# A change to a kernel

A Trainium2 kernel in Tile. Each change is traced through the code before it is run; then its result is given, and at the end why.

## The inputs

From the reference program:

~~~python
D_MODEL = 1024
BATCH = 1
SEQ = 256
DEPTH = 2
N_MIXERS = 2
N_EVEN = (DEPTH + 1) // 2
N_ODD = DEPTH // 2
MLA_HEADS = 16
QK_NOPE = 64
QK_ROPE = 32
V_DIM = 64
Q_LORA = 384
KV_LORA = 256
MLA_IN = Q_LORA + KV_LORA + QK_ROPE
ROPE_THETA = 10000.0
Q_BLOCK = 128
NEG_INF = -1e30
S5_GROUP = 16
S5_GROUPS = D_MODEL // S5_GROUP
S5_STATE = 64
DT_MIN = 0.001
DT_MAX = 0.1
D_FF = 2816
N_EXPERTS = 8
TOP_K = 2
D_FF_EXPERT = 3584
EPS = 1e-6
kernel_name = "hybrid_mla_s5_moe_trunk"
~~~

The reference program's inputs, by name, type and shape:

~~~text
x: float32 [1, 256, 1024]
positions: int32 [1, 256]
mix_norm: float32 [2, 1024]
ffn_norm: float32 [2, 1024]
final_norm: float32 [1024]
mla_w_in: float32 [1, 1024, 672]
mla_q_norm: float32 [1, 384]
mla_w_uq: float32 [1, 384, 1536]
mla_kv_norm: float32 [1, 256]
mla_w_ukv: float32 [1, 256, 2048]
mla_w_o: float32 [1, 1024, 1024]
ffn_w_gate: float32 [1, 1024, 2816]
ffn_w_up: float32 [1, 1024, 2816]
ffn_w_down: float32 [1, 2816, 1024]
s5_w_in: float32 [1, 1024, 1024]
s5_lambda_re: float32 [1, 64, 64]
s5_lambda_im: float32 [1, 64, 64]
s5_log_dt: float32 [1, 64]
s5_b_re: float32 [1, 64, 64, 16]
s5_b_im: float32 [1, 64, 64, 16]
s5_c_re: float32 [1, 64, 16, 64]
s5_c_im: float32 [1, 64, 16, 64]
s5_d: float32 [1, 64, 16]
s5_w_glu: float32 [1, 1024, 2048]
moe_w_router: float32 [1, 1024, 8]
moe_w_gate: float32 [1, 8, 1024, 3584]
moe_w_up: float32 [1, 8, 1024, 3584]
moe_w_down: float32 [1, 8, 3584, 1024]
~~~

## The kernel

This version passes the check below. Parts that the changes do not touch are left out, as marked.

~~~python
import math
from contextlib import ExitStack
import numpy as np
import concourse.bass as bass
import concourse.tile as tile
from concourse import mybir
from concourse._compat import with_exitstack
F32 = mybir.dt.float32
F32R = mybir.dt.float32r
BF16 = mybir.dt.bfloat16
I32 = mybir.dt.int32
AF = mybir.ActivationFunctionType
ALU = mybir.AluOpType
AX = mybir.AxisListType
PSUM = bass.MemoryType.PSUM
P = 128
D = 1024
KB = D // P
TOK = 256
TB = TOK // P
EPS = 1e-6
HEADS = 16
NPAIR = HEADS // 2
QL, KVL, PE = 384, 256, 32
SCALE = 1.0 / math.sqrt(96.0)
DFF = 2816
NFB = DFF // P
CH = 8
NCK = TOK // CH
UNIT = 2048
RING, RING2, LOOK = 4, 7, 3
NE = 8
FF = 3584
NCH = FF // 512
MAGIC = 12582912.0
INV2PI = 0.15915494309189535
PI2_A = 6.28125
PI2_B = 0.0019350051879882812
PI2_C = 2.0 * math.pi - PI2_A - PI2_B
LOG2E = 1.4426950408889634
LN2_A = 0.693359375
LN2_B = math.log(2.0) - LN2_A
SAFE_PI = 3.1415925
C_ID, C_MASK, C_TRI, C_IOTA, C_INVF, C_E8, C_SGN = 0, 128, 256, 384, 512, 528, 536
C_N = 538
G_MIX0, G_FFN0, G_MIX1, G_FFN1, G_Q, G_KV, G_D = 0, 8, 16, 24, 32, 35, 37
G_N = 45
class Trunk:
    def __init__(self, ctx, tc, a, out):
        self.tc, self.nc, self.a, self.out = tc, tc.nc, a, out
        pool = lambda name, **k: ctx.enter_context(tc.tile_pool(name=name, **k))
# ... lines 52 to 56 left out
        self.sp = pool("sp", bufs=LOOK + 1)
# ... lines 58 to 60 left out
        self.ps = pool("ps", bufs=1, space=PSUM)
    def acc(self, name="acc"):
        return self.ps.tile([P, 512], F32, tag="acc", name=name, bufs=4)
    def gu(self, shape=(P, 512), name="gu"):
        return self.ps.tile(list(shape), F32, tag="gu", name=name, bufs=2)
    def tp(self, shape=(P, 512), name="tp"):
        return self.ps.tile(list(shape), F32, tag="tp", name=name, bufs=2)
    def plan(self):
        a = self.a
        P_ = self.parts = []
        uid = 0
        def unit(src, *parts):
            nonlocal uid
            uid += 1
            return [(uid, src, c0, c1) for c0, c1 in parts]
        two = ((0, 1024), (1024, 2048))
        for u in range(4):
# ... lines 78 to 90 left out
        for u in range(4):
            P_ += unit(a["s5_in"][u], *two)
        for u in range(8):
            P_ += unit(a["s5_glu"][u], *two)
        self.nmoe = len(P_)
        self.pos, self.ahead, self.units = 0, 0, {}
        self.queue = {}
    def plan_moe(self):
        a = self.a
        seq = [(e, c) for e in range(NE) for c in range(NCH)]
        u = 100000 * (1 + len(self.parts))
        for i in range(len(seq) + 1):
            for (j, lo, hi) in ((i, 0, 4), (i - 1, 4, 6)):
                if 0 <= j < len(seq):
                    for k in range(lo, hi):
                        u += 1
                        src = a["moe_w"][seq[j][0], seq[j][1], k]
                        self.parts += [(u, src, 0, 1024), (u, src, 1024, 2048)]
    def part(self):
        nc = self.nc
        while self.ahead < len(self.parts) and self.ahead <= self.pos + self.look:
            u, src, c0, c1 = self.parts[self.ahead]
            if u not in self.units:
                n = max(p[3] for p in self.parts[self.ahead:self.ahead + 8] if p[0] == u)
                t = self.rings[self.nunit % len(self.rings)].tile([P, UNIT], F32, tag="w", name="w")
                self.nunit += 1
                nc.sync.dma_start(t[:, :n], src)
                self.units[u] = t
            w = self.units[u]
            hi = self.sp.tile([P, 1024], F32R, tag="whi", name="whi")
            lo = self.sp.tile([P, 1024], F32R, tag="wlo", name="wlo")
            n = c1 - c0
            nc.scalar.copy(hi[:, :n], w[:, c0:c1])
            nc.vector.tensor_sub(lo[:, :n], w[:, c0:c1], hi[:, :n].bitcast(F32))
            self.queue[self.ahead] = hi, lo
            self.ahead += 1
        self.pos += 1
        return self.queue.pop(self.pos - 1)
    def mm3(self, out, lh, ll, rh, rl, first, last):
        mm = self.nc.tensor.matmul
        mm(out, lhsT=lh, rhs=rh, start=first, stop=False)
        mm(out, lhsT=lh, rhs=rl, start=False, stop=False)
        mm(out, lhsT=ll, rhs=rh, start=False, stop=last)
    def rsqrt(self, ss, scale, name, n=1):
        v = self.nc.vector
        t = lambda k, dt=F32: self.small.tile([P, n], dt, tag=f"rq{k}{n}", name=f"{name}{k}")
        ms, a, y, u = t("m"), t("a", I32), t("y"), t("u")
        v.tensor_scalar(ms, ss, scale, EPS, op0=ALU.mult, op1=ALU.add)
        v.tensor_scalar(a, ms.bitcast(I32), 1, None, op0=ALU.logical_shift_right)
        v.tensor_scalar(y.bitcast(I32), a, -1.0, float(0x5F3759DF), op0=ALU.mult, op1=ALU.add)
        for _ in range(3):
            if n == 1:
                v.tensor_scalar(u, y, y, ms, op0=ALU.mult, op1=ALU.mult)
            else:
                v.tensor_mul(u, y, y)
                v.tensor_mul(u, u, ms)
            v.tensor_scalar(u, u, -0.5, 1.5, op0=ALU.mult, op1=ALU.add)
            v.tensor_mul(y, y, u)
        return y
    def to_T(self, blocks, g, hi, lo):
        nc = self.nc
        nb = len(blocks[0])
        for b0 in range(0, nb, 2):
            m = min(2, nb - b0)
            pt = self.tp((P, 2, TOK), name="ptT")
            for i in range(m):
                for tb in range(TB):
                    nc.tensor.transpose(pt[:, i, tb * P:(tb + 1) * P], blocks[tb][b0 + i], self.ident)
            for i in range(m):
                fb = b0 + i
                gc = self.prm[:, g + fb:g + fb + 1]
                nc.scalar.activation(hi[:, fb, :], pt[:, i, :], AF.Copy, scale=gc)
                nc.vector.scalar_tensor_tensor(lo[:, fb, :], pt[:, i, :], gc, hi[:, fb, :].bitcast(F32),
                                               op0=ALU.mult, op1=ALU.subtract)
    def xT(self, name):
        hi = self.act.tile([P, KB, TOK], F32R, tag="xh", name=name + "h")
        lo = self.act.tile([P, KB, TOK], F32R, tag="xl", name=name + "l")
        return hi, lo
    def norm(self, h, g, name):
        nc = self.nc
        xn = []
        for tb in range(TB):
            ss = self.small.tile([P, 1], F32, tag="ss", name=name + "ss")
            src = h[tb] if isinstance(h, list) else h[:, tb, :]
            x = self.tmp.tile([P, D], F32, tag="xn", name=name + "xn")
            nc.scalar.activation(x, src, AF.Square, accum_out=ss)
            r = self.rsqrt(ss, 1.0 / D, name)
            nc.vector.tensor_scalar(x, src, r, None, op0=ALU.mult)
            xn.append(x)
        hi, lo = self.xT(name)
        self.to_T([[xn[tb][:, i * P:(i + 1) * P] for i in range(KB)] for tb in range(TB)], g, hi, lo)
        return hi, lo, xn
    def sincos(self, pool, ang, out_c, out_s, shape, tag):
        v = self.nc.vector
        for out, off, add in ((out_c, 0.25, math.pi / 2), (out_s, 0.0, 0.0)):
            k = pool.tile(shape, F32, tag=tag + "k", name=tag + "k")
            r = pool.tile(shape, F32, tag=tag + "r", name=tag + "r")
# ... lines 188 to 193 left out
            if add:
                v.tensor_scalar(r, r, add, None, op0=ALU.add)
            v.tensor_scalar(r, r, SAFE_PI, -SAFE_PI, op0=ALU.min, op1=ALU.max)
            self.nc.scalar.activation(out, r, AF.Sin)
    def exp(self, pool, out, x, shape, tag):
        v = self.nc.vector
        n = lambda i, dt=F32: pool.tile(shape, dt, tag=f"{tag}{i}", name=f"{tag}{i}")
        r, k, q = n("r"), n("k"), n("q")
        v.tensor_scalar(r, x, 88.0, -87.0, op0=ALU.min, op1=ALU.max)
        v.tensor_scalar(k, r, LOG2E, None, op0=ALU.mult)
        v.tensor_scalar(k, k, MAGIC, None, op0=ALU.add)
        v.tensor_scalar(k, k, MAGIC, None, op0=ALU.subtract)
        v.tensor_scalar(k, k, -126.0, None, op0=ALU.max)
        v.scalar_tensor_tensor(r, k, -LN2_A, r, op0=ALU.mult, op1=ALU.add)
        v.scalar_tensor_tensor(r, k, -LN2_B, r, op0=ALU.mult, op1=ALU.add)
        v.tensor_scalar(q, r, 1.0 / 40320.0, None, op0=ALU.mult)
        for i in range(7, 0, -1):
            v.scalar_tensor_tensor(q, q, 1.0 / math.factorial(i), r, op0=ALU.add, op1=ALU.mult)
        e = n("i", I32)
        v.tensor_scalar(e, k, 8388608.0, 127.0 * 8388608.0, op0=ALU.mult, op1=ALU.add)
        v.scalar_tensor_tensor(out, q, 1.0, e.bitcast(F32), op0=ALU.add, op1=ALU.mult)
    def consts(self):
        nc, c, a = self.nc, self.const, self.a
        self.cst = c.tile([P, C_N], F32, name="cst")
        nc.sync.dma_start(self.cst, a["cst"])
        self.prm = c.tile([P, G_N], F32, name="prm")
        nc.sync.dma_start(self.prm, a["prm"])
        self.ident = self.cst[:, C_ID:C_ID + P]
        self.identb = c.tile([P, P], BF16, name="identb")
        nc.vector.tensor_copy(self.identb, self.ident)
        self.maskb = c.tile([P, P], BF16, name="maskb")
        nc.vector.tensor_copy(self.maskb, self.cst[:, C_MASK:C_MASK + P])
    def rope_tables(self):
        nc, c = self.nc, self.const
        pos = c.tile([P, TB], I32, name="pos")
        nc.sync.dma_start(pos, self.a["pos"])
        posf = c.tile([P, TB], F32, name="posf")
        nc.vector.tensor_copy(posf, pos)
        ang = c.tile([P, TB, 16], F32, name="ang")
        for tb in range(TB):
            nc.vector.tensor_scalar(ang[:, tb, :], self.cst[:, C_INVF:C_INVF + 16], posf[:, tb:tb + 1], None, op0=ALU.mult)
        self.cos = c.tile([P, TB, 16], F32, name="cos")
        self.sin = c.tile([P, TB, 16], F32, name="sin")
        self.sincos(self.small, ang, self.cos, self.sin, [P, TB, 16], "rp")
    def rope(self, m, src, nh, cos, sin, outs):
        nc = self.nc
        A = m.tile([P, nh, 2, 16], F32, tag=f"ra{nh}", name="ra")
        B = m.tile([P, nh, 2, 16], F32, tag=f"rb{nh}", name="rb")
        s3 = src.rearrange("p (n f) -> p n f", f=16)
        bc = lambda t: t[:, None, :].to_broadcast([P, 2 * nh, 16])
        nc.vector.tensor_tensor(A.rearrange("p n t f -> p (n t) f"), s3, bc(cos), op=ALU.mult)
        nc.vector.tensor_tensor(B.rearrange("p n t f -> p (n t) f"), s3, bc(sin), op=ALU.mult)
        for o in outs:
            nc.vector.tensor_tensor(o[:, :, 0, :], A[:, :, 0, :], B[:, :, 1, :], op=ALU.subtract)
            nc.vector.tensor_tensor(o[:, :, 1, :], A[:, :, 1, :], B[:, :, 0, :], op=ALU.add)
    def mla(self):
        with self.tc.tile_pool(name="mla", bufs=1, reuse_waits="tile") as m:
            with self.tc.tile_pool(name="mlat", bufs=1, reuse_waits="tile") as t:
                st = self.mla_proj(m, t)
            with self.tc.tile_pool(name="mlap", bufs=1, reuse_waits="tile") as t:
                return self.mla_attend(m, t, *st)
    def mla_proj(self, m, t):
        nc, a = self.nc, self.a
        x = [t.tile([P, D], F32, tag=f"x{i}", name="x0") for i in range(TB)]
        for tb in range(TB):
            nc.sync.dma_start(x[tb], a["xn"][:, tb])
        self.consts()
        self.rope_tables()
        xh, xl, _ = self.norm(x, G_MIX0, "n0")
        pj = [[self.acc("pj") for _ in range(2)] for _ in range(TB)]
        cols = ((0, 384), (384, 672))
        for kb in range(KB):
            wh, wl = self.part()
            for tb in range(TB):
                ts = slice(tb * P, (tb + 1) * P)
                for i, (c0, c1) in enumerate(cols):
                    self.mm3(pj[tb][i][:, :c1 - c0], xh[:, kb, ts], xl[:, kb, ts], wh[:, c0:c1], wl[:, c0:c1],
                             kb == 0, kb == KB - 1)
        cq, raw = [], []
        for tb in range(TB):
            q = t.tile([P, QL], F32, tag="cq", name="cq", bufs=2)
            k = t.tile([P, KVL + PE], F32, tag="ckv", name="ckv", bufs=2)
            nc.vector.tensor_copy(q, pj[tb][0][:, :QL])
            nc.scalar.copy(k, pj[tb][1][:, :KVL + PE])
            cq.append([q[:, i * P:(i + 1) * P] for i in range(3)])
            raw.append((q, k))
        cqh = t.tile([P, 3, TOK], F32R, name="cqh")
        cql = t.tile([P, 3, TOK], F32R, name="cql")
        self.to_T(cq, G_Q, cqh, cql)
        ss = self.small.tile([P, 2 * TB], F32, tag="ss2", name="ss2")
        jk = t.tile([P, QL], F32, tag="jk", name="jk", bufs=1)
# ... lines 285 to 288 left out
        sq = m.tile([P, TB], F32, name="sq")
        nc.vector.tensor_scalar(sq, r[:, 0:TB], SCALE, None, op0=ALU.mult)
        ckv, kpe = [], []
        for tb, (q, k) in enumerate(raw):
            nc.vector.tensor_scalar(k[:, :KVL], k[:, :KVL], r[:, TB + tb:TB + tb + 1], None, op0=ALU.mult)
            ckv.append([k[:, i * P:(i + 1) * P] for i in range(2)])
            kp = t.tile([P, 4, 2, 16], F32, tag="kp", name="kp", bufs=2)
# ... lines 296 to 298 left out
        qnh = m.tile([P, NPAIR, TOK], F32R, name="qnh")
        qnl = m.tile([P, NPAIR, TOK], F32R, name="qnl")
        qph = m.tile([P, 4, TOK], F32R, name="qph")
        qpl = m.tile([P, 4, TOK], F32R, name="qpl")
        pn = [self.acc("pqn") for _ in range(4)]
        pq = [self.gu(name="pqp") for _ in range(TB)]
        for kb in range(3):
            wh, wl = self.part()
            for pr in range(NPAIR):
                s = slice(pr * P, (pr + 1) * P)
                self.mm3(pn[pr // 2][:, (pr % 2) * TOK:(pr % 2 + 1) * TOK], wh[:, s], wl[:, s],
                         cqh[:, kb, :], cql[:, kb, :], kb == 0 and pr % 2 == 0, kb == 2 and pr % 2 == 1)
            wh, wl = self.part()
            for tb in range(TB):
                ts = slice(tb * P, (tb + 1) * P)
                self.mm3(pq[tb], cqh[:, kb, ts], cql[:, kb, ts], wh[:, :512], wl[:, :512], kb == 0, kb == 2)
        kvh = t.tile([P, 2, TOK], F32R, name="kvh")
        kvl = t.tile([P, 2, TOK], F32R, name="kvl")
        self.to_T(ckv, G_KV, kvh, kvl)
        kph = m.tile([P, TOK], F32R, name="kph")
        kpl = m.tile([P, TOK], F32R, name="kpl")
        pt = self.tp(name="kpT")
        for tb in range(TB):
            nc.tensor.transpose(pt[:, tb * P:(tb + 1) * P], kpe[tb], self.ident)
        nc.scalar.copy(kph, pt[:, :TOK])
        nc.vector.tensor_sub(kpl, pt[:, :TOK], kph.bitcast(F32))
        qp = []
        for tb in range(TB):
            o = t.tile([P, HEADS, 2, 16], F32, tag="qp", name="qp", bufs=2)
            self.rope(t, pq[tb], HEADS, self.cos[:, tb, :], self.sin[:, tb, :], [o])
            qp.append(o.rearrange("p h t f -> p (h t f)"))
        for pr in range(0, NPAIR, 2):
            pk = pn[pr // 2].rearrange("p (a t) -> p a t", a=2)
            nc.scalar.copy(qnh[:, pr:pr + 2, :], pk)
            nc.vector.tensor_sub(qnl[:, pr:pr + 2, :], pk, qnh[:, pr:pr + 2, :].bitcast(F32))
        knh = m.tile([P, NPAIR, TOK], F32R, name="knh")
        knl = m.tile([P, NPAIR, TOK], F32R, name="knl")
        vh = m.tile([P, TB, NPAIR, 3, 64], F32R, name="vh")
        vl = m.tile([P, TB, NPAIR, 3, 64], F32R, name="vl")
        for z in (vh, vl):
            nc.gpsimd.memset(z[:, :, :, 1, :].bitcast(F32), 0.0)
        wkv = [self.part() for _ in range(2)]
        for pr in range(0, NPAIR, 2):
            pk = self.gu((P, 2, TOK), name="pk")
            for i in range(2):
                s = slice((pr + i) * P, (pr + i + 1) * P)
                for kb in range(2):
                    wh, wl = wkv[kb]
                    self.mm3(pk[:, i, :], wh[:, s], wl[:, s], kvh[:, kb, :], kvl[:, kb, :], kb == 0, kb == 1)
            nc.scalar.copy(knh[:, pr:pr + 2, :], pk)
            nc.vector.tensor_sub(knl[:, pr:pr + 2, :], pk, knh[:, pr:pr + 2, :].bitcast(F32))
        for b in range(0, 4, 2):
            pt = self.tp((P, 2, TOK), name="qpT")
            for i in range(2):
                for tb in range(TB):
                    nc.tensor.transpose(pt[:, i, tb * P:(tb + 1) * P], qp[tb][:, (b + i) * P:(b + i + 1) * P], self.ident)
            nc.scalar.copy(qph[:, b:b + 2, :], pt)
            nc.vector.tensor_sub(qpl[:, b:b + 2, :], pt, qph[:, b:b + 2, :].bitcast(F32))
        wkv = [self.part() for _ in range(2)]
        for tb in range(TB):
            ts = slice(tb * P, (tb + 1) * P)
            for n in range(2):
                pv = self.acc("pv")
                s = slice(n * 512, (n + 1) * 512)
                for kb in range(2):
                    wh, wl = wkv[kb]
                    self.mm3(pv, kvh[:, kb, ts], kvl[:, kb, ts], wh[:, s], wl[:, s], kb == 0, kb == 1)
                src = pv.rearrange("p (n t f) -> p n t f", t=2, f=64)
                dh = vh[:, tb, 4 * n:4 * n + 4, 0:3:2, :]
                dl = vl[:, tb, 4 * n:4 * n + 4, 0:3:2, :]
                nc.scalar.copy(dh, src)
                nc.vector.tensor_tensor(dl, src, dh.bitcast(F32), op=ALU.subtract)
        return sq, qnh, qnl, qph, qpl, knh, knl, kph, kpl, vh, vl
    def mla_attend(self, m, t, sq, qnh, qnl, qph, qpl, knh, knl, kph, kpl, vh, vl):
        nc, a = self.nc, self.a
        h1 = self.act.tile([P, TB, D], F32, name="h1")
        nc.sync.dma_start(h1, a["xp"])
        oh, ol = self.xT("oT")
        def scores(hd):
            S = self.gu(name="S") if hd % 4 < 2 else self.acc("S")
            r, pr = 64 * (hd % 2), hd // 2
            e, pb = 32 * (hd % 4), hd // 4
            for qb in range(TB):
                out = S[:, qb * TOK:(qb + 1) * TOK]
                qs = slice(qb * P, (qb + 1) * P)
                self.mm3(out, qnh[r:r + 64, pr, qs], qnl[r:r + 64, pr, qs], knh[r:r + 64, pr, :], knl[r:r + 64, pr, :], True, False)
                self.mm3(out, qph[e:e + 32, pb, qs], qpl[e:e + 32, pb, qs], kph[e:e + 32, :], kpl[e:e + 32, :], False, False)
                nc.tensor.matmul(out[:, qb * P:(qb + 1) * P], lhsT=self.identb, rhs=self.maskb, start=False, stop=True)
            nm = self.small.tile([P, 2], F32, tag="nm", name="nm", bufs=4)
            rs = self.small.tile([P, 2], F32, tag="rsum", name="rsum", bufs=4)
            rr = self.small.tile([P, 2], F32, tag="rr", name="rr", bufs=4)
            p = t.tile([P, 3 * P], F32, tag="p", name="p", bufs=4)
            for qb, (s0, s1, c0, c1) in enumerate(((0, P, 0, P), (TOK, 2 * TOK, P, 3 * P))):
                nc.vector.tensor_reduce(nm[:, qb:qb + 1], S[:, s0:s1], op=ALU.max, axis=AX.X, negate=True)
            nc.vector.tensor_mul(nm, nm, sq)
            for qb, (s0, s1, c0, c1) in enumerate(((0, P, 0, P), (TOK, 2 * TOK, P, 3 * P))):
                nc.scalar.activation(p[:, c0:c1], S[:, s0:s1], AF.Exp, bias=nm[:, qb:qb + 1], scale=sq[:, qb:qb + 1],
                                     accum_out=rs[:, qb:qb + 1])
            nc.vector.reciprocal(rr, rs)
            for qb, (c0, c1) in enumerate(((0, P), (P, 3 * P))):
                nc.vector.tensor_scalar(p[:, c0:c1], p[:, c0:c1], rr[:, qb:qb + 1], None, op0=ALU.mult)
            return p
        def p_T(p):
            pt = self.tp(name="pT")
            for i in range(3):
                nc.tensor.transpose(pt[:, i * P:(i + 1) * P], p[:, i * P:(i + 1) * P], self.ident)
            th = t.tile([P, 3 * P], F32R, tag="pth", name="pth", bufs=4)
            tl = t.tile([P, 3 * P], F32R, tag="ptl", name="ptl", bufs=4)
            nc.scalar.copy(th, pt[:, :3 * P])
            nc.vector.tensor_sub(tl, pt[:, :3 * P], th.bitcast(F32))
            return th, tl
        def pv(pr, pts):
            o = self.acc("oT")[:, :TOK]
            mm = nc.tensor.matmul
            n = 0
            for s, (th, tl) in enumerate(pts):
                for kb in range(TB):
                    vs = [z[:, kb, pr].rearrange("p t f -> p (t f)")[:, 64 * s:64 * s + P] for z in (vh, vl)]
                    if kb == 0:
                        os, cs = slice(0, TOK), (slice(0, 2 * P),)
                    else:
                        os, cs = slice(P, TOK), (slice(2 * P, 3 * P),)
                    self.mm3(o[:, os], vs[0], vs[1], th[:, cs[0]], tl[:, cs[0]], n == 0, n == 3)
                    n += 1
            src = o.rearrange("p (c j) -> p j c", j=CH)
            dh = oh[:, pr, :].rearrange("p (j c) -> p j c", j=CH)
            dl = ol[:, pr, :].rearrange("p (j c) -> p j c", j=CH)
            nc.scalar.copy(dh, src)
            nc.vector.tensor_tensor(dl, src, dh.bitcast(F32), op=ALU.subtract)
        po = {}
        def wo_part(n, pr):
            if pr == 0:
                po[n] = [self.acc("po") for _ in range(TB)]
            if pr % 2 == 0:
                self.wo = self.part()
            wh, wl = self.wo
            s = slice((pr % 2) * 512, (pr % 2 + 1) * 512)
# ... lines 436 to 444 left out
        for pr in range(NPAIR + 1):
            if pr + 1 < NPAIR:
                sc[pr + 1] = [scores(2 * pr + 2), scores(2 * pr + 3)]
            if 0 <= pr - 1 < NPAIR:
                pv(pr - 1, pts.pop(pr - 1))
            if pr < NPAIR:
                pts[pr] = [p_T(p) for p in sc.pop(pr)]
        for n in range(2):
            for pr in range(NPAIR):
                wo_part(n, pr)
        return h1
    def ffn(self, h, f, side):
        nc, a = self.nc, self.a
        xh, xl, _ = self.norm(h, G_FFN0, "n1")
        po = [[self.acc("fo") for _ in range(2)] for _ in range(TB)]
        hT = {}
        down = {}
        def gate_up(fb):
            pg = self.gu((P, 2, TOK), name="pg")
            for hf in range(2):
                wh, wl = self.part()
                for k in range(4):
                    kb = hf * 4 + k
                    for g in range(2):
                        s = slice(k * TOK + g * P, k * TOK + (g + 1) * P)
                        self.mm3(pg[:, g, :], wh[:, s], wl[:, s], xh[:, kb, :], xl[:, kb, :], kb == 0 and g == 0, kb == KB - 1 and g == 1)
            sl = f.tile([P, TOK], F32, tag="sl", name="sl", bufs=2)
            nc.scalar.activation(sl, pg[:, 0, :], AF.Silu)
            nc.vector.tensor_mul(sl, sl, pg[:, 1, :])
            th = f.tile([P, TOK], F32R, tag="th", name="th", bufs=3)
            tl = f.tile([P, TOK], F32R, tag="tl", name="tl", bufs=3)
            nc.scalar.copy(th, sl)
            nc.vector.tensor_sub(tl, sl, th.bitcast(F32))
            hT[fb] = th, tl
        def down_part(fb):
            wh, wl = self.part()
            th, tl = hT.pop(fb)
            for tb in range(TB):
                ts = slice(tb * P, (tb + 1) * P)
                for n in range(2):
                    s = slice(n * 512, (n + 1) * 512)
                    self.mm3(po[tb][n], th[:, ts], tl[:, ts], wh[:, s], wl[:, s], fb == 0, fb == NFB - 1)
# ... lines 487 to 496 left out
    def cmul(self, pool, outs, x, y, shape, tag):
        v = self.nc.vector
        t = [pool.tile(shape, F32, tag=f"{tag}{i}", name=f"{tag}{i}") for i in range(2)]
        v.tensor_tensor(t[0], x[0], y[0], op=ALU.mult)
        v.tensor_tensor(t[1], x[1], y[1], op=ALU.mult)
        v.tensor_tensor(outs[0], t[0], t[1], op=ALU.subtract)
        t = [pool.tile(shape, F32, tag=f"{tag}{i}", name=f"{tag}{i}") for i in range(2)]
        v.tensor_tensor(t[0], x[0], y[1], op=ALU.mult)
        v.tensor_tensor(t[1], x[1], y[0], op=ALU.mult)
        v.tensor_tensor(outs[1], t[0], t[1], op=ALU.add)
    def s5_tables(self, m, t):
        nc, a, v = self.nc, self.a, self.nc.vector
        G = 64
        inp = t.tile([P, 3, G], F32, name="s5p")
        nc.gpsimd.dma_start(inp, a["s5p"])
        sgn = self.cst[:, C_SGN + 1:C_SGN + 2]
        n = lambda nm: t.tile([P, G], F32, tag="z_" + nm, name="z_" + nm)
        lr, li, dt, th, mag = inp[:, 0], n("li"), n("dt"), n("th"), n("mag")
# ... lines 515 to 522 left out
        self.pr = m.tile([P, 9, G], F32, name="pr")
        self.pi = m.tile([P, 9, G], F32, name="pi")
        self.m8 = m.tile([P, G], F32, name="m8")
        pr, pi = self.pr, self.pi
        nc.gpsimd.memset(pr[:, 0, :], 1.0)
        nc.gpsimd.memset(pi[:, 0, :], 0.0)
        v.tensor_mul(pr[:, 1, :], mag, cs)
        v.tensor_mul(pi[:, 1, :], mag, sn)
# ... lines 531 to 540 left out
        g = t.tile([P, 2, G], F32, name="gri")
# ... lines 542 to 546 left out
        for i, (x, y, op) in enumerate(((lr, li, ALU.add), (li, lr, ALU.subtract))):
            if i == 0:
                v.tensor_mul(u1, am, lr)
                v.tensor_mul(u2, pi[:, 1, :], li)
                v.tensor_add(u1, u1, u2)
            else:
                v.tensor_mul(u1, pi[:, 1, :], lr)
                v.tensor_mul(u2, am, li)
                v.tensor_sub(u1, u1, u2)
            v.tensor_mul(g[:, i, :], u1, den)
        H = (t.tile([P, 8, G], F32, name="Hr"), t.tile([P, 8, G], F32, name="Hi"))
        gb = [g[:, i:i + 1, :].to_broadcast([P, 8, G]) for i in range(2)]
        self.Bt = m.tile([P, 2, G], F32, name="Bt")
# ... lines 560 to 562 left out
        E = m.tile([P, G, NCK], F32, name="E")
        F = m.tile([P, G, NCK], F32, name="F")
        self.E, self.F = E, F
        nc.gpsimd.memset(E[:, :, 0], 1.0)
        nc.gpsimd.memset(F[:, :, 0], 0.0)
        r = [(cs, sn)]
        for i in range(7):
            q = (t.tile([P, G], F32, tag="rc", name="rc", bufs=2), t.tile([P, G], F32, tag="rs", name="rs", bufs=2))
            self.cmul(t, q, r[-1], r[-1], [P, G], "rq")
            r.append(q)
            if i >= 2:
                k = 1 << (i - 2)
                if k == 1:
                    v.tensor_copy(E[:, :, 1], q[0])
                    v.tensor_copy(F[:, :, 1], q[1])
                else:
                    h = max(1, k // 2)
                    for c0 in range(0, k, h):
                        qb = [z[:, :, None].to_broadcast([P, G, h]) for z in q]
                        sl = slice(c0, c0 + h)
                        so = slice(k + c0, k + c0 + h)
                        self.cmul(t, (E[:, :, so], F[:, :, so]), (E[:, :, sl], F[:, :, sl]), qb, [P, G, h], "EF")
                        yield
        self.M = m.tile([P, G, P], F32, name="M")
        for b in range(8):
            gs = slice(b * 8, b * 8 + 8)
            B = t.tile([P, 2, 8, 16], F32, tag="Bb", name="Bb", bufs=2)
            nc.gpsimd.dma_start(B, a["s5b"][b])
            mt = [t.tile([P, 8, 8, 16], F32, tag=f"mt{i}", name=f"mt{i}") for i in range(2)]
            for i in range(2):
# ... lines 593 to 602 left out
    def s5(self, h, m, t):
# ... lines 604 to 606 left out
        xh, xl, _ = self.norm(h, G_MIX1, "n2")
        uT = t.tile([P, KB, TOK], F32, name="uT")
# ... lines 609 to 617 left out
        CP, T, U, W = {}, {}, {}, {}
        def tables(b):
            gs = slice(b * 8, b * 8 + 8)
            bc = t.tile([P, 4, 8, 16], F32, tag="bc", name="bc", bufs=2)
# ... lines 622 to 624 left out
            cp = t.tile([P, 8, 9, 16], F32, tag="cp", name="cp", bufs=2)
            ct = t.tile([P, 8, 9, 16], F32, tag="t16", name="ct", bufs=2)
# ... lines 627 to 630 left out
            bt = [t.tile([P, 8, 16], F32, tag=f"bt{i}", name=f"bt{i}") for i in range(2)]
# ... lines 632 to 634 left out
            kk = t.tile([16, 8, P], F32, tag="t16", name="kk", bufs=2)
            tt = t.tile([P, 8, P], F32, tag="tt", name="tt", bufs=2)
# ... lines 637 to 646 left out
            m8 = t.tile([P, 8, NCK], F32, tag="m8b", name="m8b", bufs=2)
# ... lines 648 to 650 left out
        def rot(src, E, F, name):
            t1 = t.tile([P, 8 * NCK], F32, tag="t1", name=name + "1", bufs=2)
            t2 = t.tile([P, 8 * NCK], F32, tag="t2", name=name + "2", bufs=2)
            v.tensor_tensor(t1, src, E, op=ALU.mult)
            v.tensor_tensor(t2[0:64], src[64:P], F[64:P], op=ALU.mult)
            v.tensor_tensor(t2[64:P], src[0:64], F[0:64], op=ALU.mult)
            return t1, t2
        def stateful(b):
            gs = slice(b * 8, b * 8 + 8)
            X = t.tile([NCK, 8, 8, 16], F32, tag="t16", name="X", bufs=2)
# ... lines 661 to 669 left out
            u = t.tile([P, 8, NCK], F32, tag="U", name="U", bufs=2)
            nc.scalar.copy(u, pu)
            S = self.tp((P, 8, NCK), name="pS")
# ... lines 673 to 675 left out
            E, F = fl(self.E[:, gs, :]), fl(self.F[:, gs, :])
            t1, t2 = rot(fl(S), E, F, "ri")
            v.tensor_tensor(t1, t1, t2, op=ALU.add)
            z = t.tile([P, 8 * NCK], F32, tag="z", name="z", bufs=1)
            v.tensor_tensor_scan(z, fl(T[b][1]), t1, 0.0, op0=ALU.mult, op1=ALU.add)
            t1, t2 = rot(z, E, F, "ro")
            w = t.tile([P, 8, NCK], F32, tag="W", name="W", bufs=2)
# ... lines 683 to 686 left out
        def output(b):
            u, w, cp, tt = U.pop(b), W.pop(b), CP.pop(b), T.pop(b)[0]
            y = t.tile([NCK, 8, 8, 16], F32, tag="t16", name="Y", bufs=2)
            for q in range(2):
                py = self.tp((NCK, 4, P), name="py")
                for i in range(4):
                    g = q * 4 + i
                    mm(py[:, i, :], lhsT=u[:, g, :], rhs=tt[:, g, :], start=True, stop=False)
                    mm(py[:, i, :], lhsT=w[:, g, :], rhs=cp[:, g, 1:9, :].rearrange("p d h -> p (d h)"), start=False, stop=True)
                nc.scalar.copy(y[:, :, q * 4:q * 4 + 4, :], py.rearrange("c g (j h) -> c j g h", j=8))
            yt = self.tp((P, 8, NCK), name="yT")
            for j in range(8):
                nc.tensor.transpose(yt[:, j, :], y[:, j].rearrange("c g h -> c (g h)"), self.ident[0:NCK, 0:NCK])
            yd = t.tile([P, TOK], F32, tag="yd", name="yd", bufs=2)
            v.scalar_tensor_tensor(yd, uT[:, b, :], self.prm[:, G_D + b:G_D + b + 1], yt.rearrange("p j c -> p (j c)"),
                                   op0=ALU.mult, op1=ALU.add)
            nc.scalar.activation(yd, yd, AF.Gelu_apprx_tanh)
            nc.scalar.copy(gh[:, b, :], yd)
            v.tensor_sub(gl[:, b, :], yd, gh[:, b, :].bitcast(F32))
        pz = {}
        def glu(nh, b):
            if b == 0:
                pz[nh] = [[self.acc("pz") for _ in range(2)] for _ in range(TB)]
            wh, wl = self.part()
            for tb in range(TB):
                ts = slice(tb * P, (tb + 1) * P)
                for i in range(2):
                    s = slice(i * 512, (i + 1) * 512)
                    self.mm3(pz[nh][tb][i], gh[:, b, ts], gl[:, b, ts], wh[:, s], wl[:, s], b == 0, b == KB - 1)
        def glu_out(nh):
            for tb in range(TB):
                sg = self.tmp.tile([P, 512], F32, tag="xn", name="sg")
                nc.scalar.activation(sg, pz[nh][tb][1], AF.Sigmoid)
                v.tensor_mul(sg, sg, pz[nh][tb][0])
                hs = h[:, tb, nh * 512:(nh + 1) * 512]
                v.tensor_add(hs, hs, sg)
# ... lines 723 to 733 left out
        def rest():
            for b in range(8):
                glu(1, b)
            glu_out(1)
        return rest
    def route(self, h, m):
        nc, a, v = self.nc, self.a, self.nc.vector
        mm = nc.tensor.matmul
        one = lambda shape, nm, dt=F32: m.tile(shape, dt, name=nm)
        wr = one([P, KB * NE], "wr")
        nc.sync.dma_start(wr, a["wr"])
        gN = one([P, D], "gN")
        nc.sync.dma_start(gN, a["gN"].to_broadcast([P, D]))
        wrh, wrl = one([P, KB * NE], "wrh", F32R), one([P, KB * NE], "wrl", F32R)
        nc.scalar.copy(wrh, wr)
        v.tensor_sub(wrl, wr, wrh.bitcast(F32))
        xh, xl, xn = self.norm(h, G_FFN1, "n3")
        lg = one([P, TB, NE], "lg")
        for tb in range(TB):
            ts = slice(tb * P, (tb + 1) * P)
            pl = self.tp((P, NE), name="plg")
            for kb in range(KB):
                s = slice(kb * NE, (kb + 1) * NE)
                self.mm3(pl, xh[:, kb, ts], xl[:, kb, ts], wrh[:, s], wrl[:, s], kb == 0, kb == KB - 1)
            v.tensor_copy(lg[:, tb, :], pl)
        self.xnh = self.act.tile([P, TB, D], F32R, tag="xh", name="xnh")
        self.xnl = self.act.tile([P, TB, D], F32R, tag="xl", name="xnl")
        for tb in range(TB):
            v.tensor_mul(xn[tb], xn[tb], gN)
            nc.scalar.copy(self.xnh[:, tb, :], xn[tb])
            v.tensor_sub(self.xnl[:, tb, :], xn[tb], self.xnh[:, tb, :].bitcast(F32))
        self.comb = one([P, TB, NE], "comb")
        mask = one([P, TB, NE], "mask")
        e8 = self.cst[:, C_E8:C_E8 + NE]
        for tb in range(TB):
            mx = one([P, 8], f"mx{tb}")
            ix = one([P, 8], f"ix{tb}", mybir.dt.uint32)
            fx = one([P, 8], f"fx{tb}")
            v.max(out=mx, in_=lg[:, tb, :])
            v.max_index(out=ix, in_max=mx, in_values=lg[:, tb, :])
            v.tensor_copy(fx, ix)
# ... lines 775 to 790 left out
        tri = one([P, P], "tri", BF16)
        v.tensor_copy(tri, self.cst[:, C_TRI:C_TRI + P])
        pp = self.tp((P, 3, NE), name="ppos")
        mm(pp[:, 0, :], lhsT=tri, rhs=mb[:, 0, :], start=True, stop=True)
        mm(pp[:, 1, :], lhsT=ones, rhs=mb[:, 0, :], start=True, stop=False)
        mm(pp[:, 1, :], lhsT=tri, rhs=mb[:, 1, :], start=False, stop=True)
        mm(pp[:, 2, :], lhsT=ones, rhs=mb[:, 0, :], start=True, stop=False)
        mm(pp[:, 2, :], lhsT=ones, rhs=mb[:, 1, :], start=False, stop=True)
        self.slot = one([P, 2, TB, NE], "slot")
        v.tensor_tensor(self.slot[:, 0], pp[:, 0:2, :], mask, op=ALU.mult)
# ... lines 801 to 803 left out
        cnt = one([P, 1], "cnt")
        v.tensor_reduce(cnt, pp[:, 2, :], op=ALU.max, axis=AX.X)
        self.cnt = one([P, 1], "cnti", I32)
        v.tensor_copy(self.cnt, cnt)
    def experts(self, h, m, half):
# ... lines 809 to 811 left out
        def gather(e):
            S = m.tile([P, TB, P], F32R, tag="S", name="S", bufs=2)
            for tb in range(TB):
                v.tensor_scalar(S[:, tb, :], self.cst[:, C_IOTA:C_IOTA + P], self.slot[:, half, tb, e:e + 1], None, op0=ALU.is_equal)
            gh = m.tile([P, KB, P], F32R, tag="gh", name="gh", bufs=2)
            gl = m.tile([P, KB, P], F32R, tag="gl", name="gl", bufs=2)
            for q in range(2):
# ... lines 819 to 826 left out
                qs = slice(q * 4, q * 4 + 4)
                nc.scalar.copy(gh[:, qs, :], pt)
                v.tensor_sub(gl[:, qs, :], pt, gh[:, qs, :].bitcast(F32))
            pt = self.tp((P, TOK), name="pST")
            for tb in range(TB):
                nc.tensor.transpose(pt[:, tb * P:(tb + 1) * P], S[:, tb, :].bitcast(F32), self.ident)
            ST = m.tile([P, TOK], F32R, tag="ST", name="ST", bufs=2)
            nc.scalar.copy(ST, pt)
            gath[e] = gh, gl, ST
        def up(e, c, prev):
            gh, gl, _ = gath[e]
            pg, pu = self.acc("pg"), self.acc("pu")
            for kb in range(KB):
                wh, wl = self.part()
                for i, o in enumerate((pg, pu)):
                    s = slice(i * 512, (i + 1) * 512)
# ... lines 843 to 845 left out
            sl = m.tile([P, 512], F32, tag="sl", name="sl", bufs=2)
# ... lines 847 to 849 left out
        def turn(e, c):
            sl = hT.pop((e, c))
            pt = self.tp((P, 4, P), name="phT")
            for i in range(4):
                nc.tensor.transpose(pt[:, i, :], sl[:, i * P:(i + 1) * P], self.ident)
            th = m.tile([P, 4, P], F32R, tag="th", name="th", bufs=2)
            tl = m.tile([P, 4, P], F32R, tag="tl", name="tl", bufs=2)
            nc.scalar.copy(th, pt)
            v.tensor_sub(tl, pt, th.bitcast(F32))
            hT[e, c] = th, tl
        def down(e, c):
            th, tl = hT.pop((e, c))
            if c == 0:
                y[e] = [self.gu(name="py") for _ in range(2)]
            for fb in range(4):
                wh, wl = self.part()
                for n in range(2):
                    s = slice(n * 512, (n + 1) * 512)
                    self.mm3(y[e][n], th[:, fb, :], tl[:, fb, :], wh[:, s], wl[:, s],
                             c == 0 and fb == 0, c == NCH - 1 and fb == 3)
        def scatter(e):
            ST = gath.pop(e)[2]
            yh = m.tile([P, D], F32R, tag="yh", name="yh")
            yl = m.tile([P, D], F32R, tag="yl", name="yl")
            for n in range(2):
                s = slice(n * 512, (n + 1) * 512)
                nc.scalar.copy(yh[:, s], y[e][n])
                v.tensor_sub(yl[:, s], y[e][n], yh[:, s].bitcast(F32))
            for n in range(2):
                s = slice(n * 512, (n + 1) * 512)
                for tb in range(TB):
                    ts = slice(tb * P, (tb + 1) * P)
                    ps = self.tp(name="psc")
                    mm(ps, lhsT=ST[:, ts], rhs=yh[:, s], start=True, stop=False)
                    mm(ps, lhsT=ST[:, ts], rhs=yl[:, s], start=False, stop=True)
                    v.scalar_tensor_tensor(h[:, tb, s], ps, self.comb[:, tb, e:e + 1], h[:, tb, s], op0=ALU.mult, op1=ALU.add)
        seq = [(e, c) for e in range(NE) for c in range(NCH)]
        gather(0)
        for i, (e, c) in enumerate(seq):
            up(e, c, seq[i - 1] if i else None)
            if i:
                down(*seq[i - 1])
# ... lines 892 to 898 left out
    def moe(self, h, m):
        self.route(h, m)
        self.experts(h, m, 0)
        n = self.nc.values_load(self.cnt[0:1, 0:1], min_val=0, max_val=TOK)
        with self.tc.If(n > P):
            self.plan_moe()
            self.experts(h, m, 1)
    def final(self, h, m):
        nc, v = self.nc, self.nc.vector
        gF = m.tile([P, D], F32, name="gF")
        nc.sync.dma_start(gF, self.a["gF"].to_broadcast([P, D]))
        dst = self.out.rearrange("(c j) d -> j c d", j=CH)
        for tb in range(TB):
            ss = self.small.tile([P, 1], F32, tag="ss", name="fss")
            x = self.tmp.tile([P, D], F32, tag="xn", name="fx")
            nc.scalar.activation(x, h[:, tb, :], AF.Square, accum_out=ss)
            r = self.rsqrt(ss, 1.0 / D, "nf")
            v.scalar_tensor_tensor(x, h[:, tb, :], r, gF, op0=ALU.mult, op1=ALU.mult)
            for j in range(4):
                q = (nc.sync, nc.scalar)[j % 2]
                q.dma_start(dst[tb * 4 + j], x[j * NCK:(j + 1) * NCK, :])
@with_exitstack
def trunk_kernel(ctx: ExitStack, tc: tile.TileContext, a, out, stage=9):
    nc = tc.nc
    t = Trunk(ctx, tc, a, out)
    h = t.mla()
    if stage == 1:
        nc.sync.dma_start(out.rearrange("(b p) d -> p b d", p=P), h)
        return
    with tc.tile_pool(name="s5m", bufs=1, reuse_waits="tile") as sm:
        with tc.tile_pool(name="ffn", bufs=1, reuse_waits="tile") as f:
            side = t.s5_tables(sm, f)
            t.ffn(h, f, side)
            for _ in side:
                pass
        if stage == 2:
            nc.sync.dma_start(out.rearrange("(b p) d -> p b d", p=P), h)
            return
        with tc.tile_pool(name="s5t", bufs=1, reuse_waits="tile") as f:
            rest = t.s5(h, sm, f)
    with tc.tile_pool(name="moe", bufs=1, reuse_waits="tile") as m, \
            tc.tile_pool(name="ring2", bufs=RING2, reuse_waits="tile") as r2:
        t.rings = t.rings + [r2] * RING2
        t.nunit = 0
        t.plan_moe()
        rest()
        if stage == 3:
            nc.sync.dma_start(out.rearrange("(b p) d -> p b d", p=P), h)
            return
        t.moe(h, m)
        t.final(h, m)
def pack(inputs):
# ... lines 951 to 956 left out
    o["xp"] = tok(x.reshape(NCK, CH, D).transpose(1, 0, 2).reshape(TOK, D))
    o["pos"] = c(f("positions").reshape(TB, P).T)
    cst = np.zeros((P, C_N), np.float32)
    i = np.arange(P)
    cst[:, C_ID:C_ID + P] = np.eye(P)
    cst[:, C_MASK:C_MASK + P] = np.where(i[None, :] > i[:, None], -1e30, 0.0)
    cst[:, C_TRI:C_TRI + P] = i[:, None] < i[None, :]
    cst[:, C_IOTA:C_IOTA + P] = i[None, :]
    cst[:, C_INVF:C_INVF + 16] = (np.float32(10000.0) ** (-np.arange(0, 32, 2, dtype=np.float32) / np.float32(32))).astype(np.float32)
    cst[:, C_E8:C_E8 + 8] = np.arange(8)
    cst[:, C_SGN] = np.where(i < 64, 1.0, -1.0)
    cst[:, C_SGN + 1] = np.where(i < 64, -1.0, 1.0)
    o["cst"] = cst
    col = lambda v: v.reshape(-1, P).T
    o["prm"] = c(np.concatenate([col(f("mix_norm")[0]), col(f("ffn_norm")[0]), col(f("mix_norm")[1]), col(f("ffn_norm")[1]),
# ... lines 972 to 978 left out
    gu = np.stack([f("ffn_w_gate")[0], f("ffn_w_up")[0]], axis=1).reshape(KB, P, 2, NFB, P)
# ... lines 980 to 999 left out
    o["moe_w"] = w
    return o
def kernel(**inputs):
    import concourse.bacc as _bacc
# ... lines 1004 to 1007 left out
    for name, v in pack(inputs).items():
        arrays[f"in_{name}"] = v
        args[name] = nc.dram_tensor(f"in_{name}", v.shape, mybir.dt.from_np(v.dtype), kind="ExternalInput").ap()
    out = nc.dram_tensor("out_0", (TOK, D), F32, kind="ExternalOutput").ap()
    with _tile.TileContext(nc) as tc:
        trunk_kernel(tc, args, out)
    r = _run(nc, [arrays], core_ids=[0])
    return r.results[0]["out_0"].reshape(1, TOK, D)
~~~

## The check

Each version is built for the chip and then run in the instruction-level simulator with its race detector on. The run must end, and the outputs must be finite and agree with the reference within bounds. A version can fail by a data race, a semaphore race, a deadlock, NaN or inf, wrong values, a read of memory that it has not written, or a refusal by the build. The simulator fills memory that was never written with NaN and refuses most reads of bytes that still belong to an earlier tile. Tile gives a tile its slot at its first write; tiles of one tag take their slots in the order in which the code first writes them, while other ready work may be reordered; a deadlock over slots is found when the kernel is built.

## Change 1, to the kernel above

~~~diff
--- before.py
+++ after.py
@@ -28,6 +28,7 @@
 CH = 8
 NCK = TOK // CH
 UNIT = 2048
+MANUAL = True
 RING, RING2, LOOK = 4, 7, 3
 NE = 8
 FF = 3584
@@ -220,9 +221,9 @@
         nc.sync.dma_start(self.prm, a["prm"])
         self.ident = self.cst[:, C_ID:C_ID + P]
         self.identb = c.tile([P, P], BF16, name="identb")
-        nc.vector.tensor_copy(self.identb, self.ident)
+        nc.gpsimd.tensor_copy(self.identb, self.ident)
         self.maskb = c.tile([P, P], BF16, name="maskb")
-        nc.vector.tensor_copy(self.maskb, self.cst[:, C_MASK:C_MASK + P])
+        nc.gpsimd.tensor_copy(self.maskb, self.cst[:, C_MASK:C_MASK + P])
     def rope_tables(self):
         nc, c = self.nc, self.const
         pos = c.tile([P, TB], I32, name="pos")
@@ -258,8 +259,8 @@
         for tb in range(TB):
             nc.sync.dma_start(x[tb], a["xn"][:, tb])
         self.consts()
+        xh, xl, _ = self.norm(x, G_MIX0, "n0")
         self.rope_tables()
-        xh, xl, _ = self.norm(x, G_MIX0, "n0")
         pj = [[self.acc("pj") for _ in range(2)] for _ in range(TB)]
         cols = ((0, 384), (384, 672))
         for kb in range(KB):
@@ -920,6 +921,8 @@
 @with_exitstack
 def trunk_kernel(ctx: ExitStack, tc: tile.TileContext, a, out, stage=9):
     nc = tc.nc
+    if MANUAL:
+        ctx.enter_context(tc.manual_schedule())
     t = Trunk(ctx, tc, a, out)
     h = t.mla()
     if stage == 1:
~~~

### Trace

1. The hunks, in order.
 - A constant `MANUAL = True` is added.
 - In `consts`, the copies into `identb` and `maskb` move from `nc.vector` to `nc.gpsimd` ([128,128], F32 to BF16, SBUF).
 - In `mla_proj`, `self.norm(x, G_MIX0, "n0")` now precedes `self.rope_tables()`.
 - In `trunk_kernel`, `ctx.enter_context(tc.manual_schedule())` covers every later instruction. No tag, bank, shape or index is altered directly, but the issue order on each engine is.

2. Are the GpSimd copies legal? Source `self.cst` and both destinations are SBUF tiles. The Trainium skill lists `tensor_copy` among GpSimd's operations and bars that engine from PSUM only. The source is written by `nc.sync.dma_start(self.cst, a["cst"])` just above. The readers, the mask matmuls in `scores`, are tracked tile accesses. This closes.

3. Does the moved `norm` read something not yet written? It reads `x`, loaded by the DMAs above it, and `self.prm` and `self.ident`, both set in `self.consts()`, which still comes first. It does not touch `self.cos` or `self.sin`; those are first used by `rope` later in `mla_proj`. The move closes.

4. What does manual scheduling remove? As the name says, the scheduler no longer reorders: each engine's stream follows the code. The question becomes whether some instruction waits for a slot whose release needs an instruction later on the same engine. ScalarE and VectorE queues are strict FIFO, as the Trainium skill states, so such a wait blocks everything behind it.

5. Weight parts first. `self.sp` has `bufs=LOOK + 1`, which is 4, for each of `whi` and `wlo`. `part()` loops while `self.ahead <= self.pos + self.look`. The assignment of `self.look` is in a left-out line; the names and the pool size point to 3. First call: pos 0, parts 0 to 3 are written, part 0 returned. Second call: pos 1, part 4 is written into part 0's slot. In the `pj` loop part 0's matmuls are already in the code by then, and they need only earlier copies, so this is sound. A middle trip, call 5, writes part 8 over part 4, likewise after its matmuls.

6. The `pqn` loop takes parts 8 to 13, each used before the next call. Part 13's call writes part 16 over part 12, whose matmuls precede it. Sound.

7. Then `wkv = [self.part() for _ in range(2)]` takes parts 14 and 15 with no matmul between. The call for 14 leaves parts 14 to 17 in the four slots. The call for 15 has pos 15, so part 18 is written: `nc.scalar.copy(hi[:, :n], ...)` into part 14's slot and `nc.vector.tensor_sub(lo...)` likewise. Both wait for the last matmul reading part 14, which is in the loop below, at `pr = 6`, `i = 1`.

8. Can PE reach that matmul? `pk = self.gu(...)` has two banks. At `pr` 0 and 2 they are filled; the earlier `pq` tiles are released by `rope`, which precedes. At `pr = 4` the third `pk` needs the first one's readers, `nc.scalar.copy(knh[:, pr:pr + 2, :], pk)` and the matching `tensor_sub`. Those come after part 18's copies in the code. ScalarE is stopped at part 18's `hi` copy, which waits for PE; PE waits for ScalarE's `knh` copy. VectorE closes the same circle through `lo`. Without manual order the `knh` copy is ready and could pass the blocked prefetch.

9. Could a smaller `look` escape? With 2, part 17 would take the slot of part 13, already consumed, and no cycle would form here. But then one of the `LOOK + 1` buffers would be spare. The hidden line leaves this doubt.

10. The second `wkv` pair, parts 16 and 17, writes part 20 over part 16. Its matmuls fill four `pv` tiles in four `acc` slots, and `pn`'s readers are earlier, so PE finishes without ScalarE. No cycle there.

11. Attention: four `p` buffers hold the scores of two pairs; `pv(pr - 1, ...)` comes before `p_T` for `pr`, so four `pth` slots suffice. `down` and `glu` use each part at once. The left-out orders in `ffn` and `s5` cannot be judged.

12. Weighing: the copies and moved call are sound. The cycle between part 18's prefetch and the third `pk`, fixed by code order, is certain if `look` equals `LOOK`. It would be found when the kernel is built, before any value exists. The forecast is a deadlock.

Verdict before the run: it deadlocks (chance of passing: 13 in 100).

### Result

The version deadlocked.

~~~text
DeadlockException: Deadlock detected!
Tile whi_621 (needed by I-623, InstTensorCopy from kernel.py::124) is waiting for a slot of tag 'whi' (without tag= or offset=, a tile's tag is its name) of pool 'sp' (bufs=4); all of that tag's slots are held by whi_519, whi_529, whi_559, whi_615.
Tile pk_655 (needed by I-656, InstMatmult from kernel.py::132) is waiting for a slot of tag 'gu' of pool 'ps' (bufs=2); all of that tag's slots are held by pk_625, pk_640.
Tile w_1523 (needed by I-1524, InstDMACopy from kernel.py::118) is waiting for a slot of tag 'w' (without tag= or offset=, a tile's tag is its name) of pool 'ring' (bufs=4); all of that tag's slots are held by w_1451, w_1485, w_619, w_703.
If the tiles on a line above must be live at the same time, raise bufs= for their tag or give some of them another tag.
  line 1015, in kernel: with _tile.TileContext(nc) as tc:
~~~

## Trying a fix

Steps 7 and 8 found this fault. `whi_621` is part 18's copy; `whi_519`, `whi_529`, `whi_559`, `whi_615` are parts 14 to 17. `pk_655` is the third `pk`, behind `pk_625` and `pk_640` in `gu`. The `w_1523` line likely follows from `w_619` waiting for its copies. A repair must let all key matmuls finish before any `knh` copy: `acc` has four slots for four tiles.

~~~diff
--- before.py
+++ after.py
@@ -341,5 +341,5 @@
         wkv = [self.part() for _ in range(2)]
         for pr in range(0, NPAIR, 2):
-            pk = self.gu((P, 2, TOK), name="pk")
+            pk = self.acc("pk").rearrange("p (a t) -> p a t", a=2)
             for i in range(2):
                 s = slice((pr + i) * P, (pr + i + 1) * P)
~~~

The four `pk` tiles take the four `acc` slots, which `pn` leaves through copies earlier in the code. TensorE then passes part 14's last matmul without a `knh` copy, so part 18 gets its slot. The four `pv` tiles wait only for `pk` readers, which precede part 20's copies. No memory is added and each accumulation still fills one bank. The risk is a second cycle in the left-out orders of `ffn`, `s5` or `experts`. Chance of passing: 77 in 100.

The patched version passed the check.

The run confirms that the build finds no deadlock and that the outputs agree with the reference; it was not run on a chip. The patch cures the cycle: the third and fourth `pk` no longer wait for readers of the first two, while the `pv` tiles now wait for `pk` readers. "must let all key matmuls finish before any `knh` copy" is too strong: a spare `sp` slot would also break the cycle. "each accumulation still fills one bank" is false: each fills half, two per `pk` tile.

## Why change 1 failed

The deciding rule is that a tile takes its slot at its first write, and tiles of one tag are first written in code order; the check's text states it. Under `manual_schedule()` each engine's stream also keeps code order, as the result bears out. Before the change, other ready work could be reordered, so the `knh` copies could pass the blocked prefetch.

On a chip. The build stops while the instructions are being ordered, so no program exists and nothing reaches a chip.

The trace in hindsight. Steps 7 and 8 decided it. Step 5 is off by one in "call 5, writes part 8 over part 4": the fifth call has position 4 and writes part 7 over part 3; the sixth writes part 8. Its conclusion stands.

The left-out `self.look` was guessed as 3 in step 5 and doubted in step 9. Four live `whi` tiles with a fifth waiting rule out a smaller value, and 3 fits both runs. The copies and the moved `norm` of steps 2 and 3 stay in the patched version. Step 10's pair, still two single calls, ran to the end there, although its `pv` tiles then followed `pk` in `acc`. The left-out orders of step 11 passed as well.

To carry over. When each engine keeps code order, ask of every first write that needs an occupied slot whether the last use of the earlier tile in that slot waits, directly or through other engines, for an instruction that comes later on the writing engine. A prefetch helper called several times before its results are used is one place to look.
